# A change to a kernel

A Trainium2 kernel in Tile for eight cores. Each change is traced through the code before it is run; then its result is given, and at the end why.

## The inputs

From the reference program:

~~~python
D_MODEL = 1024
BATCH = 1
SEQ = 1024
DEPTH = 1
DEC_BATCH = 1
DEC_SEQ = 512
PAST_LEN = 128
MIX_WIDTH = D_MODEL
HEAD_DIM = 64
D_FOURIER = MIX_WIDTH // 2
D_LRU = MIX_WIDTH - D_FOURIER
N_FOURIER_HEADS = D_FOURIER // HEAD_DIM
N_LRU_HEADS = D_LRU // HEAD_DIM
D_IN = D_FOURIER + 2 * D_LRU
CONV_WIDTH = 4
CONV_PAD_LEFT = 2
CONV_PAD_RIGHT = CONV_WIDTH - 1 - CONV_PAD_LEFT
LRU_C = 8.0
D_FF = 4 * D_MODEL
N_MOD = 6
EPS = 1e-6
kernel_name = "hybrid_fnet_rglru_adaln_encoder"
_drawn_inputs = setup_float32
def setup_float32(seed: int = 0) -> dict:
    key = jax.random.key(0)
    ks = jax.random.split(key, 24)
    f32 = jnp.float32
    nrm = lambda k, shape, scale: (jax.random.normal(k, shape, f32) * scale).astype(f32)
    a0 = jax.random.uniform(ks[18], (DEPTH, 2, D_LRU), f32, 0.9, 0.999)
    return {
        "x_prompt": nrm(ks[0], (BATCH, SEQ, D_MODEL), 1.0),
        "x_sample": nrm(ks[1], (DEC_BATCH, DEC_SEQ, D_MODEL), 1.0),
        "c_prompt": nrm(ks[2], (BATCH, D_MODEL), 1.0),
        "c_sample": nrm(ks[3], (DEC_BATCH, D_MODEL), 1.0),
        "g_mix": 1.0 + nrm(ks[4], (DEPTH, D_MODEL), 0.02),
        "g_mlp": 1.0 + nrm(ks[5], (DEPTH, D_MODEL), 0.02),
        "w_mod": nrm(ks[6], (DEPTH, D_MODEL, N_MOD * D_MODEL), 0.5 * D_MODEL ** -0.5),
        "b_mod": nrm(ks[7], (DEPTH, N_MOD * D_MODEL), 0.02),
        "w_in": nrm(ks[8], (DEPTH, D_MODEL, D_IN), D_MODEL ** -0.5),
        "w_fourier": nrm(ks[9], (DEPTH, N_FOURIER_HEADS, HEAD_DIM, HEAD_DIM), HEAD_DIM ** -0.5),
        "conv_w": nrm(ks[10], (DEPTH, CONV_WIDTH, D_LRU), 0.5),
        "conv_b": nrm(ks[11], (DEPTH, D_LRU), 0.02),
        "w_rgate": nrm(ks[12], (DEPTH, 2, N_LRU_HEADS, HEAD_DIM, HEAD_DIM), HEAD_DIM ** -0.5),
        "b_rgate": nrm(ks[13], (DEPTH, 2, N_LRU_HEADS, HEAD_DIM), 0.02),
        "w_igate": nrm(ks[14], (DEPTH, 2, N_LRU_HEADS, HEAD_DIM, HEAD_DIM), HEAD_DIM ** -0.5),
        "b_igate": nrm(ks[15], (DEPTH, 2, N_LRU_HEADS, HEAD_DIM), 0.02),
        "lru_lambda": jnp.log(a0) - jnp.log1p(-a0),
        "w_out": nrm(ks[16], (DEPTH, MIX_WIDTH, D_MODEL), MIX_WIDTH ** -0.5),
        "w_ff1": nrm(ks[17], (DEPTH, D_MODEL, D_FF), D_MODEL ** -0.5),
        "w_ff2": nrm(ks[19], (DEPTH, D_FF, D_MODEL), D_FF ** -0.5),
        "g_final": 1.0 + nrm(ks[20], (D_MODEL,), 0.02),
    }
def setup_float32(seed=0):
    import zlib
    import numpy as np
    out = dict(_drawn_inputs(seed))
    spreads = {}
    factors = {'g_mix': 8.0,
     'g_mlp': 18.057,
     'conv_b': 3.863,
     'b_rgate': 23.038,
     'b_igate': 8.0,
     'g_final': 8.049}
    for name, (base, spread) in spreads.items():
        noise = np.random.default_rng([zlib.crc32(name.encode()), seed]).standard_normal(out[name].shape)
        drawn = base * np.exp(spread * noise) if base else spread * noise
        out[name] = __import__('jax').numpy.asarray(drawn.astype(out[name].dtype))
    for name, factor in factors.items():
        out[name] = (out[name] * factor).astype(out[name].dtype)
    return out
def setup_inputs():
    return {k: jnp.asarray(v).astype(jnp.bfloat16) for k, v in setup_float32(0).items()}
~~~

## The kernel

This version passes the check below.

~~~python
import numpy as np
import ml_dtypes
import concourse.bass as bass
from concourse import mybir
from concourse.masks import make_identity
ACT = mybir.ActivationFunctionType
ALU = mybir.AluOpType
BF = mybir.dt.bfloat16
F32 = mybir.dt.float32
EPS = 1e-6
AXES = ("core_a", "core_b", "hbm")
GROUPS = [list(range(8))]
RSQ = ACT.Sqrt
RT2 = float(np.sqrt(2.0))
def input_shard_spec():
    return {
        "x_prompt": (None, AXES, None),
        "x_sample": (None, AXES, None),
        "w_fourier": (None, AXES, None, None),
        "conv_w": (None, None, AXES),
        "conv_b": (None, AXES),
        "w_rgate": (None, None, AXES, None, None),
        "b_rgate": (None, None, AXES, None),
        "w_igate": (None, None, AXES, None, None),
        "b_igate": (None, None, AXES, None),
        "lru_lambda": (None, None, AXES),
    }
def _tables():
    s = np.arange(512)[:, None]
    f = np.concatenate([np.arange(0, 513, 2), np.arange(1, 512, 2)])[None, :]
    ang = 2 * np.pi * ((s * f) % 1024) / 1024
    c = (np.cos(ang) / 32).reshape(4, 128, 513).transpose(1, 0, 2).reshape(128, 2052)
    sn = (np.sin(ang) / 32).reshape(4, 128, 513).transpose(1, 0, 2).copy()
    sn[:, :, 256] = 0.0
    sn = sn.reshape(128, 2052)
    d = np.arange(64)
    a = 2 * np.pi * ((d[:, None] * d[None, :]) % 64) / 64
    c64 = np.concatenate([np.cos(a), np.cos(a), np.sin(a), np.sin(a)], axis=1) / 8
    b = ml_dtypes.bfloat16
    return c.astype(b), sn.astype(b), c64.astype(b), np.eye(128)[::-1].astype(b)
def kernel(tc, ins, outs):
    nc = tc.nc
    pid = nc.partition_id()
    V, S, G, T, SY = nc.vector, nc.scalar, nc.gpsimd, nc.tensor, nc.sync
    np_c, np_s, np_c64, np_j = _tables()
    d_c = nc.inline_tensor(np_c, name="dft_c")
    d_s = nc.inline_tensor(np_s, name="dft_s")
    d_c64 = nc.inline_tensor(np_c64, name="dft_c64")
    d_j = nc.inline_tensor(np_j, name="antiid")
    def after(i, j, sync=True):
        cls = mybir.DependencyClass.Sync if sync else mybir.DependencyClass.NoSync
        tc.add_manual_dep(i.ins, j.ins.name, mybir.DependencyInfo(cls, mybir.DependencyReason.DATA), reason="order")
    from contextlib import ExitStack
    with ExitStack() as es:
        cst = es.enter_context(tc.tile_pool(name="cst", bufs=1))
        big = es.enter_context(tc.tile_pool(name="big", bufs=1))
        def at(name, shape, dt, kb):
            return big.tile(list(shape), dt, name=name, tag=name, offset=int(kb * 1024))
        def ct(name, shape, dt):
            return cst.tile(list(shape), dt, name=name)
        wk = es.enter_context(tc.tile_pool(name="wk", bufs=2))
        psp = es.enter_context(tc.tile_pool(name="psp", bufs=1, space=bass.MemoryType.PSUM))
        NB = {"z": 2, "g": 4, "h": 2}
        def ps(tag="g", shape=(128, 512), dt=F32):
            return psp.tile(list(shape), dt, name="ps_" + tag, tag=tag, bufs=NB[tag])
        xin = [at("xin0", [128, 1024], BF, 44), at("xin1", [64, 1024], BF, 46)]
        cT = ct("cT", [128, 2, 8], BF)
        S.dma_start(out=cT[:, 0, :], in_=ins["c_prompt"][0].rearrange("(p t) -> p t", t=8))
        SY.dma_start(out=xin[1][:], in_=ins["x_sample"][0])
        SY.dma_start(out=xin[0][:], in_=ins["x_prompt"][0])
        SY.dma_start(out=cT[:, 1, :], in_=ins["c_sample"][0].rearrange("(p t) -> p t", t=8))
        wmod1 = at("wmod1", [128, 8, 256], BF, 32)
        wm = ins["w_mod"][0].rearrange("(p t) n -> p t n", t=8)
        S.dma_start(out=wmod1[:], in_=wm[:, :, bass.ds(pid * 256, 256)])
        bmod = ct("bmod", [1, 768], BF)
        SY.dma_start(out=bmod[:, 0:256], in_=ins["b_mod"][:, bass.ds(pid * 256, 256)])
        win = at("win", [128, 8, 192], BF, 104)
        for b in range(3):
            SY.dma_start(out=win[:, :, b * 64:(b + 1) * 64],
                         in_=ins["w_in"][0, :, bass.ds(pid * 64 + b * 512, 64)].rearrange("(t p) c -> p t c", p=128))
        sv = ct("sv", [8, 128], BF)
        gsrc = ct("gsrc", [24, 128], BF)
        c64 = ct("c64", [64, 256], BF)
        wf = ct("wf", [64, 64], BF)
        jj_ = ct("jj", [128, 128], BF)
        wgd = ct("wgd", [128, 2, 64], BF)
        SY.dma_start(out=gsrc[0:8, :], in_=ins["g_mix"][0].rearrange("(t p) -> t p", p=128))
        SY.dma_start(out=gsrc[8:16, :], in_=ins["g_mlp"][0].rearrange("(t p) -> t p", p=128))
        SY.dma_start(out=gsrc[16:24, :], in_=ins["g_final"].rearrange("(t p) -> t p", p=128))
        SY.dma_start(out=c64[:], in_=d_c64[:, :])
        SY.dma_start(out=wf[:], in_=ins["w_fourier"][0, 0])
        SY.dma_start(out=jj_[:], in_=d_j[:, :])
        SY.dma_start(out=bmod[:, 256:768], in_=ins["b_mod"][:, bass.ds(pid * 512 + 2048, 512)])
        V.memset(sv[:], 0.0)
        G.dma_start(out=sv[7:8, :], in_=ins["lru_lambda"].rearrange("o a d -> o (a d)"))
        G.dma_start(out=sv[0:4, 0:64], in_=ins["conv_w"][0])
        G.dma_start(out=sv[4:5, 0:64], in_=ins["conv_b"][:, :])
        G.dma_start(out=sv[5:6, :], in_=ins["b_rgate"][:, :, 0, :].rearrange("o a d -> o (a d)"))
        G.dma_start(out=sv[6:7, :], in_=ins["b_igate"][:, :, 0, :].rearrange("o a d -> o (a d)"))
        SY.dma_start(out=wgd[:, 0, :], in_=ins["w_rgate"][0, :, 0].rearrange("a d e -> (a d) e"))
        SY.dma_start(out=wgd[:, 1, :], in_=ins["w_igate"][0, :, 0].rearrange("a d e -> (a d) e"))
        ident = ct("ident", [128, 128], BF)
        make_identity(nc, ident[:])
        identf = ct("identf", [16, 16], F32)
        make_identity(nc, identf[:])
        identh = ct("identh", [128, 128], BF)
        V.tensor_scalar(identh[:], ident[:], 0.25, None, op0=ALU.mult)
        onesm = ct("onesm", [128, 128], BF)
        V.memset(onesm[:], 1.0 / 1024)
        epsc = ct("epsc", [128, 1], F32)
        V.memset(epsc[:], EPS)
        oneb = ct("oneb", [1, 2], BF)
        V.memset(oneb[:], 1.0)
        CN = [128, 64]
        CS = [slice(0, 128), slice(128, 192)]
        xP = at("xP", [128, 8, 8, 128], BF, 80)
        xS = at("xS", [128, 8, 8, 64], BF, 96)
        yA = [at("yAP", [128, 8, 128], BF, 145), at("yAS", [128, 8, 64], BF, 144)]
        mall1 = at("mall1", [16, 256], F32, 190.5)
        mall2 = at("mall2", [16, 512], F32, 191.5)
        cc_cm = tc.collective(replica_groups=GROUPS, sems=6,
                              shared_outs=[xP[:], xS[:], yA[0][:], yA[1][:], mall1[:], mall2[:]])
        cc = cc_cm.__enter__()
        warm = ct("warm", [128, 1], F32)
        S.activation(warm[:], epsc[:], RSQ)
        ssx = ct("ssx", [128, 2], F32)
        xh = [at("xh0", [128, 1024], BF, 48), at("xh1", [64, 1024], BF, 50)]
        xhT = [at("xhT0", [128, 8, 128], BF, 52), at("xhT1", [128, 8, 64], BF, 54)]
        xo = at("xo", [128, 8, 192], BF, 147)
        modrow1 = ct("modrow1", [2, 256], F32)
        rs_own = {}
        def norm(c):
            n = CN[c]
            if c:
                S.activation(xh[c][:], xin[c][:], ACT.Square, accum_out=ssx[0:n, c:c + 1])
            else:
                V.scalar_tensor_tensor(out=xh[c][:], in0=xin[c][:], scalar=1.0, in1=xin[c][:], op0=ALU.mult, op1=ALU.mult,
                                       accum_out=ssx[0:n, c:c + 1])
            rs_own[c] = S.activation(ssx[0:n, c:c + 1], ssx[0:n, c:c + 1], RSQ, scale=1.0 / 1024, bias=epsc[0:n, :])
            V.reciprocal(ssx[0:n, c:c + 1], ssx[0:n, c:c + 1])
            V.tensor_scalar(xh[c][:], xin[c][:], ssx[0:n, c:c + 1], None, op0=ALU.mult)
        def own(c):
            n = CN[c]
            p = ps("g", (128, 8, n), BF)
            for t in range(8):
                T.transpose(p[:, t, :], xh[c][:, t * 128:(t + 1) * 128], ident[0:n, 0:n])
            V.tensor_copy(xhT[c][:, 0:4], p[:, 0:4])
            (V.tensor_copy if c else (lambda o, i: S.activation(o, i, ACT.Copy)))(xhT[c][:, 4:8], p[:, 4:8])
            dst = (xP, xS)[c]
            return cc.remote_dma_broadcast_einops(dst[:], xhT[c][:], remote_sem=cc.sems[c], repeat="R p t f -> S p R t f")
        norm(1)
        norm(0)
        inc_s = own(1)
        sc = ct("sc", [128, 2, 8], F32)
        i0 = S.activation(sc[:], cT[:], ACT.Tanh, scale=0.5)
        for i in rs_own.values():
            after(i0, i, sync=False)
        cs = ct("cs", [128, 2, 8], F32)
        V.tensor_scalar(cs[:], cT[:], 0.5, None, op0=ALU.mult)
        sil = ct("sil", [128, 2, 8], BF)
        V.scalar_tensor_tensor(out=sil[:], in0=sc[:], scalar=1.0, in1=cs[:], op0=ALU.add, op1=ALU.mult)
        pm = ps("z", (2, 512))
        for t in range(8):
            T.matmul(pm[:, 0:256], lhsT=sil[:, :, t], rhs=wmod1[:, t, :], start=(t == 0), stop=False)
        T.matmul(pm[:, 0:256], lhsT=oneb[:], rhs=bmod[:, 0:256], start=False, stop=True)
        V.tensor_copy(modrow1[:], pm[:, 0:256])
        inc_m1 = cc.remote_dma_broadcast_einops(mall1[:], modrow1[:], remote_sem=cc.sems[2], repeat="R c n -> S (R c) n")
        inc_p = own(0)
        trig_p = cc.last_trigger
        cc.wait_inc(cc.sems[1], inc_s, acquire=[xS[:]])
        cc.wait_inc(cc.sems[2], inc_m1, acquire=[mall1[:]])
        cc.wait_inc(cc.sems[0], inc_p, acquire=[xP[:]])
        for c in (1, 0):
            n = CN[c]
            p = ps("g", (128, 8, n), BF)
            for t in range(8):
                T.transpose(p[:, t, :], xin[c][:, t * 128:(t + 1) * 128], ident[0:n, 0:n])
            S.activation(xo[:, :, CS[c]], p[:], ACT.Copy)
        loads = []
        def wload(out, in_):
            i = SY.dma_start(out=out, in_=in_)
            after(i, trig_p if len(loads) < 3 else loads[-3])
            loads.append(i)
        dft = [at("dftc", [128, 4, 513], BF, 113), at("dfts", [128, 4, 513], BF, 117.125)]
        wload(dft[0][:].rearrange("p a b -> p (a b)"), d_c[:, :])
        wload(dft[1][:].rearrange("p a b -> p (a b)"), d_s[:, :])
        wmod2 = at("wmod2", [128, 8, 512], BF, 181.5)
        for h in range(2):
            wload(wmod2[:, 4 * h:4 * h + 4, :], wm[:, 4 * h:4 * h + 4, bass.ds(pid * 512 + 2048, 512)])
        wout = at("wout", [128, 8, 1024], BF, 64)
        for h in range(2):
            for r in range(2):
                wload(wout[64 * h:64 * h + 64, 4 * r:4 * r + 4],
                      ins["w_out"][0, 512 * h + 256 * r:512 * h + 256 * r + 256, :].rearrange("(r p) n -> p r n", p=64))
        w1 = []
        w1s = ins["w_ff1"][0].rearrange("(t p) n -> p t n", p=128)
        def load_w1(lo, hi):
            for q in range(lo, hi):
                w1.append(at(f"w1_{q}", [128, 8, 256], BF, 4 * q))
                wload(w1[q][:], w1s[:, :, q * 256:(q + 1) * 256])
        load_w1(0, 10)
        V.tensor_copy(sv[0:5, 64:128], sv[0:5, 0:64])
        p_sv = ps("g", (128, 128), BF)
        T.transpose(p_sv[:, 0:8], sv[:], ident[0:8, 0:8])
        svc = ct("svc", [128, 8], F32)
        V.tensor_copy(svc[:], p_sv[:, 0:8])
        p_g = ps("g", (128, 128), BF)
        T.transpose(p_g[:, 0:24], gsrc[:], ident[0:24, 0:24])
        gall = ct("gall", [128, 24], F32)
        V.tensor_copy(gall[:], p_g[:, 0:24])
        dk = ct("dk", [128, 4], F32)
        V.tensor_copy(dk[0:64, :], svc[0:64, 0:4])
        V.tensor_copy(dk[64:128, :], svc[64:128, 0:4][:, ::-1])
        dg = ct("dg", [128, 4, 128], BF)
        for k in range(4):
            V.tensor_scalar(dg[:, k, :], ident[:], dk[:, k:k + 1], None, op0=ALU.mult)
        lab = ct("lab", [128, 4], F32)
        after(S.activation(lab[:, 0:1], svc[:, 7:8], ACT.Abs), i0, sync=False)
        S.activation(lab[:, 1:2], lab[:, 0:1], ACT.Exp, scale=-1.0)
        S.activation(lab[:, 2:3], lab[:, 1:2], ACT.Ln, bias=1.0)
        i2 = S.activation(warm[:], lab[:, 2:3], ACT.Tanh)
        hs = ct("hs", [128, 3], F32)
        V.tensor_scalar(lab[:, 3:4], svc[:, 7:8], -1.0, 0.0, op0=ALU.mult, op1=ALU.max)
        V.tensor_add(lab[:, 3:4], lab[:, 3:4], lab[:, 2:3])
        for k, f in enumerate((-4.0, 4.0, -8.0)):
            V.tensor_scalar(hs[:, k:k + 1], lab[:, 3:4], f, None, op0=ALU.mult)
        hb = ct("hb", [128, 2], F32)
        V.tensor_scalar(hb[:], svc[:, 5:7], 0.5, None, op0=ALU.mult)
        wri = ct("wri", [128, 2, 128], BF)
        V.memset(wri[:], 0.0)
        V.tensor_copy(wri[0:64, :, 0:64], wgd[0:64])
        V.tensor_copy(wri[64:128, :, 64:128], wgd[64:128])
        p_gm = ps("g")
        T.matmul(p_gm[:, 0:64], lhsT=c64[:, 0:128], rhs=wf[:], start=True, stop=True)
        T.matmul(p_gm[:, 64:128], lhsT=c64[:, 64:192], rhs=wf[:], start=True, stop=True)
        T.matmul(p_gm[:, 128:192], lhsT=c64[:, 128:256], rhs=wf[:], start=True, stop=True)
        GE = ct("GE", [128, 3, 128], BF)
        V.memset(GE[:], 0.0)
        for k, (o, sg) in enumerate(((0, 1.0), (128, -1.0), (128, 1.0))):
            V.tensor_scalar(GE[0:64, k, 0:64], p_gm[0:64, o:o + 64], sg, None, op0=ALU.mult)
            V.tensor_scalar(GE[64:128, k, 64:128], p_gm[64:128, o:o + 64], sg * RT2, None, op0=ALU.mult)
        GO = ct("GO", [128, 2, 64], BF)
        for k, sg in enumerate((-1.0, 1.0)):
            V.tensor_copy(GO[0:64, k, :], p_gm[0:64, 64:128])
            V.tensor_scalar(GO[64:128, k, :], p_gm[64:128, 64:128], sg, None, op0=ALU.mult)
        dummy = at("dummy", [128, 512], BF, 60)
        G.memset(dummy[:], 0.0)
        for _ in range(8):
            T.matmul(ps("z")[:], lhsT=ident[:], rhs=dummy[:], start=True, stop=True)
        p_m = ps("g")
        for j in range(2):
            T.transpose(p_m[:, j * 16:(j + 1) * 16], mall1[:, j * 128:(j + 1) * 128], identf[:])
        modT1 = ct("modT1", [128, 16, 2], F32)
        V.tensor_copy(modT1[:].rearrange("p (r j) c -> p j r c", j=2), p_m[:, 0:32].rearrange("p (j r c) -> p j r c", j=2, c=2))
        A1 = ct("A1", [128, 8, 2], F32)
        for c in (1, 0):
            V.scalar_tensor_tensor(out=A1[:, :, c], in0=modT1[:, 8:16, c], scalar=1.0, in1=gall[:, 0:8], op0=ALU.add, op1=ALU.mult)
        wsc = at("wsc", [128, 2, 8, 192], BF, 107)
        for c in (1, 0):
            for t in range(8):
                if c:
                    V.tensor_scalar(wsc[:, c, t, :], win[:, t, :], A1[:, t, c:c + 1], None, op0=ALU.mult)
                else:
                    S.activation(wsc[:, c, t, :], win[:, t, :], ACT.Copy, scale=A1[:, t, c:c + 1])
        xS2 = at("xS2", [128, 4, 8, 128], BF, 56)
        zt = at("zt", [128, 12, 192], BF, 121.25)
        fe = at("fe", [128, 4, 128], BF, 125.75)
        fo = at("fo", [128, 4, 64], BF, 126.75)
        U = [at("U0", [128, 1028], BF, 129), at("U1", [128, 516], BF, 131.0625)]
        ug = at("ug", [128, 1536], BF, 132.125)
        uc = at("uc", [128, 3, 512], BF, 135.125)
        hh = at("hh", [128, 3, 512], BF, 138.125)
        y = [at("yP", [128, 8, 128], BF, 141.125), at("yS", [128, 8, 64], BF, 189.5)]
        for c in range(2):
            L = (1024, 512)[c]
            V.memset(U[c][:, 0:2], 0.0)
            V.memset(U[c][:, L + 1:L + 4], 0.0)
        def z_pair(b):
            p = ps("z")
            for k in range(2):
                j = 2 * b + k
                c = j // 8
                if c:
                    V.tensor_copy(xS2[:, j - 8].rearrange("p t (r f) -> p r t f", r=2), xS[:, 2 * (j - 8):2 * (j - 8) + 2])
                for t in range(8):
                    lt = xP[:, j, t, :] if c == 0 else xS2[:, j - 8, t, :]
                    T.matmul(p[:, k * 192:(k + 1) * 192], lhsT=lt, rhs=wsc[:, c, t, :], start=(t == 0), stop=(t == 7))
            dst = zt[:, 2 * b:2 * b + 2, :].rearrange("p a b -> p (a b)")
            if b % 2:
                S.activation(dst, p[:, 0:384], ACT.Copy)
            else:
                V.tensor_copy(dst, p[:, 0:384])
        chain = {}
        tmpo = {2: (44, 46, 47, 49, 51, 53), 0: (152, 174, 154, 169, 172, 179), 1: (160, 175, 162, 164, 166, 176)}
        def to_channels(q):
            c = q // 2
            p_u, p_g = ps("g"), ps("g")
            for k in range(4):
                j = 4 * q + k
                jr = (7 - j) if c == 0 else (19 - j)
                T.matmul(p_u[0:64, k * 128:(k + 1) * 128], lhsT=zt[:, j, 64:128], rhs=ident[:], start=True, stop=True)
                T.matmul(p_u[64:128, k * 128:(k + 1) * 128], lhsT=zt[:, jr, 64:128], rhs=jj_[:], start=True, stop=True)
                T.matmul(p_g[64:128, k * 128:(k + 1) * 128], lhsT=zt[:, j, 128:192], rhs=ident[:], start=True, stop=True)
            o = 512 * (q % 2)
            S.activation(U[c][0:64, 2 + o:2 + o + 512], p_u[0:64, :], ACT.Identity, bias=bcol[0:64, c:c + 1])
            V.tensor_scalar(U[c][64:128, 1 + o:1 + o + 512], p_u[64:128, :], bcol[64:128, c:c + 1], None, op0=ALU.add)
            S.activation(ug[64:128, q * 512:(q + 1) * 512], p_g[64:128, :], ACT.Identity, bias=bcol[64:128, 4 + c:5 + c])
            gt = at(f"gt{q}", [128, 512], F32, {2: 40, 0: 42, 1: 60}[q])[64:128]
            u = ug[64:128, q * 512:(q + 1) * 512]
            G.tensor_mul(gt, u, u)
            G.tensor_scalar(gt, gt, 0.044715, 1.0, op0=ALU.mult, op1=ALU.add)
            G.tensor_mul(gt, gt, u)
            chain["g", q] = gt
        def lru_gates(q):
            c = q // 2
            o = 512 * (q % 2)
            p_c = ps("g")
            for k in range(4):
                T.matmul(p_c[:], lhsT=dg[:, k, :], rhs=U[c][:, o + k:o + k + 512], start=(k == 0), stop=(k == 3))
            V.tensor_scalar(uc[:, q, :], p_c[:], svc[:, 4:5], None, op0=ALU.add)
            b = tmpo[q]
            thr = at(f"thr{q}", [128, 512], F32, b[0])
            thi = at(f"thi{q}", [128, 512], BF, b[1])
            aa = at(f"aa{q}", [128, 512], F32, b[2])
            a2 = at(f"a2{q}", [128, 512], F32, b[3])
            tl = at(f"tl{q}", [128, 512], F32, b[4])
            gx = at(f"gx{q}", [128, 512], F32, b[5])
            for g, th in enumerate((thr, thi)):
                p_t = ps("g")
                T.matmul(p_t[:], lhsT=wri[:, g, :], rhs=uc[:, q, :], start=True, stop=True)
                i = S.activation(th[:], p_t[:], ACT.Tanh, scale=0.5, bias=hb[:, g:g + 1])
                if q != 2:
                    after(i, chain["sqrt", 2], sync=False)
            S.activation(aa[:], thr[:], ACT.Exp, scale=hs[:, 0:1], bias=hs[:, 0:1])
            if q == 1:
                S.activation(a2[:], thr[:], ACT.Exp, scale=hs[:, 2:3], bias=hs[:, 2:3])
            else:
                G.tensor_mul(a2[:], aa[:], aa[:])
            chain["exp", q] = S.activation(tl[:], thr[:], ACT.Tanh, scale=hs[:, 1:2], bias=hs[:, 1:2])
            V.scalar_tensor_tensor(out=gx[:], in0=thi[:], scalar=1.0, in1=uc[:, q, :], op0=ALU.add, op1=ALU.mult)
            V.scalar_tensor_tensor(out=a2[:], in0=a2[:], scalar=1.0, in1=tl[:], op0=ALU.add, op1=ALU.mult)
            V.tensor_scalar(a2[:], a2[:], 0.0, None, op0=ALU.max)
            chain[q] = (a2, gx, aa)
        def lru_scan(q):
            a2, gx, aa = chain[q]
            i = S.activation(a2[:], a2[:], ACT.Sqrt)
            for k in ((2,) if q == 2 else (0, 1)):
                after(i, chain["exp", k], sync=False)
                after(i, chain["tanh", k], sync=False)
            chain["sqrt", q] = i
            V.tensor_mul(gx[:], gx[:], a2[:])
            init = hh[:, 0, 511:512] if q == 1 else 0.0
            V.tensor_tensor_scan(hh[:, q, :], aa[:], gx[:], init, op0=ALU.mult, op1=ALU.add)
        def gelu(q):
            gt = chain["g", q]
            u = ug[64:128, q * 512:(q + 1) * 512]
            chain["tanh", q] = S.activation(gt, gt, ACT.Tanh, scale=0.7978845608028654)
            G.tensor_scalar(gt, gt, 1.0, None, op0=ALU.add)
            G.tensor_mul(u, gt, u)
        def lru_out(q):
            c = q // 2
            rq = (1, 0, 2)[q]
            p_h = ps("g")
            T.matmul(p_h[64:128, :], lhsT=identh[:, 0:64], rhs=hh[:, q, :], start=True, stop=False)
            T.matmul(p_h[64:128, :], lhsT=identh[:, 64:128], rhs=hh[:, rq, :][:, ::-1], start=False, stop=True)
            f = CN[c]
            ov = y[0][64:128, 4 * q:4 * q + 4, :] if c == 0 else y[1][64:128, :, :]
            V.tensor_mul(ov, p_h[64:128, :].rearrange("p (s f) -> p s f", f=f),
                         ug[64:128, q * 512:(q + 1) * 512].rearrange("p (s f) -> p s f", f=f))
        for b in (4, 5):
            z_pair(b)
        sh1 = ct("sh1", [128, 8, 2], BF)
        V.tensor_copy(sh1[:], modT1[:, 0:8, :])
        p_zb = ps("h")
        for t in range(8):
            T.matmul(p_zb[0:2, 0:192], lhsT=sh1[:, t, :], rhs=win[:, t, :], start=(t == 0), stop=(t == 7))
        zb = ct("zb", [2, 192], F32)
        V.tensor_copy(zb[:], p_zb[0:2, 0:192])
        p_bc = ps("h")
        for k, (o, lo) in enumerate(((64, 0), (64, 64), (0, 0), (0, 64), (128, 64))):
            T.matmul(p_bc[lo:lo + 64, 2 * (k // 2):2 * (k // 2) + 2], lhsT=zb[:, o:o + 64], rhs=identf[0:2, 0:2], start=True, stop=True)
        bcol = ct("bcol", [128, 6], F32)
        V.tensor_copy(bcol[:, 0:4], p_bc[:, 0:4])
        V.tensor_copy(bcol[64:128, 4:6], p_bc[64:128, 4:6])
        to_channels(2)
        lru_gates(2)
        gelu(2)
        lru_scan(2)
        for b in range(4):
            z_pair(b)
        to_channels(0)
        to_channels(1)
        lru_gates(0)
        lru_gates(1)
        uf = zt[:, :, 0:64]
        G.tensor_add(fe[:, :, 0:64], uf[:, 0:4], uf[:, 4:8])
        G.tensor_sub(fo[:], uf[:, 0:4], uf[:, 4:8])
        G.tensor_copy(fe[:, :, 64:128], uf[:, 8:12])
        p_e, p_d = ps("h"), ps("h")
        for k, p in enumerate((p_e, p_d)):
            for j in range(4):
                T.matmul(p[:, 0:257], lhsT=fe[:, j, :], rhs=dft[k][:, j, 0:257], start=(j == 0), stop=(j == 3))
        Eb = at("Eb", [128, 257], BF, 127.25)
        Ob = at("Ob", [128, 257], BF, 127.8125)
        EOb = at("EOb", [128, 256], BF, 128.375)
        S.activation(Eb[:], p_e[:, 0:257], ACT.Copy)
        S.activation(Ob[:], p_d[:, 0:257], ACT.Copy)
        V.scalar_tensor_tensor(out=Eb[0:64, 0:1], in0=bcol[0:64, 2:3], scalar=32.0, in1=p_e[0:64, 0:1], op0=ALU.mult, op1=ALU.add)
        V.scalar_tensor_tensor(out=Eb[64:128, 0:1], in0=bcol[64:128, 3:4], scalar=16.0, in1=p_e[64:128, 0:1], op0=ALU.mult, op1=ALU.add)
        p_o = ps("h")
        for k in range(2):
            for j in range(4):
                T.matmul(p_o[64 * k:64 * k + 64, 0:256], lhsT=fo[:, j, :], rhs=dft[k][:, j, 257:513], start=(j == 0), stop=(j == 3))
        S.activation(EOb[:], p_o[:, 0:256], ACT.Copy)
        p_f, p_r = ps("h"), ps("h")
        T.matmul(p_f[:, 0:256], lhsT=GE[:, 0, :], rhs=Eb[:, 0:256], start=True, stop=False)
        T.matmul(p_f[:, 0:256], lhsT=GE[:, 1, :], rhs=Ob[:, 0:256], start=False, stop=True)
        T.matmul(p_r[:, 0:256], lhsT=GE[:, 0, :], rhs=Eb[:, 1:257][:, ::-1], start=True, stop=False)
        T.matmul(p_r[:, 0:256], lhsT=GE[:, 2, :], rhs=Ob[:, 1:257][:, ::-1], start=False, stop=True)
        V.tensor_copy(y[1][0:64, 0:4, :], p_f[64:128, 0:256].rearrange("p (s f) -> p s f", f=64))
        V.tensor_copy(y[1][0:64, 4:8, :], p_r[64:128, 0:256].rearrange("p (s f) -> p s f", f=64))
        S.activation(y[0][0:64, 0:4, 0:128:2], p_f[0:64, 0:256].rearrange("p (s f) -> p s f", f=64), ACT.Copy)
        S.activation(y[0][0:64, 4:8, 0:128:2], p_r[0:64, 0:256].rearrange("p (s f) -> p s f", f=64), ACT.Copy)
        p_n = ps("h")
        T.matmul(p_n[0:64, 0:256], lhsT=GO[:, 0, :], rhs=EOb[:], start=True, stop=True)
        T.matmul(p_n[0:64, 256:512], lhsT=GO[:, 1, :], rhs=EOb[:, ::-1], start=True, stop=True)
        S.activation(y[0][0:64, :, 1:128:2], p_n[0:64, :].rearrange("p (s f) -> p s f", f=64), ACT.Copy)
        pm2 = ps("z", (2, 512))
        for t in range(8):
            T.matmul(pm2[:], lhsT=sil[:, :, t], rhs=wmod2[:, t, :], start=(t == 0), stop=False)
        T.matmul(pm2[:], lhsT=oneb[:], rhs=bmod[:, 256:768], start=False, stop=True)
        modrow2 = at("modrow2", [2, 512], F32, 48)
        S.activation(modrow2[:], pm2[:], ACT.Copy)
        inc_m2 = cc.remote_dma_broadcast_einops(mall2[:], modrow2[:], remote_sem=cc.sems[3], repeat="R c n -> S (R c) n")
        cc.wait_inc(cc.sems[3], inc_m2, acquire=[mall2[:]])
        p_m2 = ps("g")
        for j in range(4):
            T.transpose(p_m2[:, j * 16:(j + 1) * 16], mall2[:, j * 128:(j + 1) * 128], identf[:])
        modT2 = ct("modT2", [128, 32, 2], F32)
        V.tensor_copy(modT2[:].rearrange("p (r j) c -> p j r c", j=4), p_m2[:, 0:64].rearrange("p (j r c) -> p j r c", j=4, c=2))
        A2 = ct("A2", [128, 8, 2], F32)
        for c in range(2):
            V.scalar_tensor_tensor(out=A2[:, :, c], in0=modT2[:, 16:24, c], scalar=1.0, in1=gall[:, 8:16], op0=ALU.add, op1=ALU.mult)
        def a2a(c):
            inc = cc.remote_dma_broadcast_einops(yA[c][:], y[c][:], remote_sem=cc.sems[4 + c], rearrange="R p S f -> S p R f")
            cc.wait_inc(cc.sems[4 + c], inc, acquire=[yA[c][:]])
        lru_out(2)
        a2a(1)
        gelu(0)
        gelu(1)
        for q in (0, 1):
            lru_scan(q)
        load_w1(10, 16)
        lru_out(0)
        lru_out(1)
        a2a(0)
        wf2 = [at(f"wf2_{q}", [128, 32, 256], BF, 80 + 16 * q) for q in range(4)]
        w2s = ins["w_ff2"][0].rearrange("(f p) n -> p f n", p=128)
        for q in range(4):
            for h in range(4):
                wload(wf2[q][:, 8 * h:8 * h + 8, :], w2s[:, 8 * h:8 * h + 8, q * 256:(q + 1) * 256])
        x1 = [at("x1P", [128, 8, 128], F32, 152), at("x1S", [128, 8, 64], F32, 150)]
        ff = [at("ffP", [128, 32, 128], BF, 160), at("ffS", [128, 32, 64], BF, 156)]
        h2 = [at("h2P", [128, 8, 128], BF, 169), at("h2S", [128, 8, 64], BF, 168)]
        sq = [at("sqP", [128, 8, 128], BF, 172), at("sqS", [128, 8, 64], BF, 171)]
        xg = [at("xgP", [128, 8, 128], BF, 175), at("xgS", [128, 8, 64], BF, 174)]
        r2 = [ct("r2P", [128, 128], F32), ct("r2S", [128, 64], F32)]
        def mix_out(c):
            n = CN[c]
            per = 4
            p_s = ps("h", (128, n))
            for b in range(8 // per):
                p_x = ps("g", (128, per, n))
                ms = range(b * per, (b + 1) * per)
                for m in ms:
                    for r in range(8):
                        T.matmul(p_x[:, m % per, :], lhsT=wout[:, r, m * 128:(m + 1) * 128], rhs=yA[c][:, r, :], start=(r == 0), stop=(r == 7))
                for m in ms:
                    V.scalar_tensor_tensor(out=x1[c][:, m, :], in0=p_x[:, m % per, :], scalar=modT2[:, m, c:c + 1], in1=xo[:, m, CS[c]],
                                           op0=ALU.mult, op1=ALU.add)
                S.activation(sq[c][:, b * per:(b + 1) * per, :], x1[c][:, b * per:(b + 1) * per, :], ACT.Square)
                for m in ms:
                    T.matmul(p_s[:], lhsT=onesm[:], rhs=sq[c][:, m, :], start=(m == 0), stop=(m == 7))
            S.activation(r2[c][:], p_s[:], RSQ, bias=epsc[:])
            V.reciprocal(r2[c][:], r2[c][:])
            for m in range(8):
                t_ = wk.tile([128, n], F32, name="xr", tag=f"xr{c}")
                V.scalar_tensor_tensor(out=t_[:], in0=x1[c][:, m, :], scalar=A2[:, m, c:c + 1], in1=r2[c][:], op0=ALU.mult, op1=ALU.mult)
                S.activation(h2[c][:, m, :], t_[:], ACT.Identity, bias=modT2[:, 8 + m, c:c + 1])
        def ff1(c):
            n = CN[c]
            per = 512 // n
            for b in range(32 // per):
                p_f = ps("z", (128, per, n))
                for k in range(per):
                    f = b * per + k
                    for t in range(8):
                        T.matmul(p_f[:, k, :], lhsT=w1[f // 2][:, t, (f % 2) * 128:(f % 2) * 128 + 128], rhs=h2[c][:, t, :],
                                 start=(t == 0), stop=(t == 7))
                rl = wk.tile([128, per, n], BF, name="rl", tag="rl")
                S.activation(rl[:], p_f[:], ACT.Relu)
                V.tensor_mul(ff[c][:, b * per:(b + 1) * per, :], rl[:], rl[:])
        for c in (1, 0):
            mix_out(c)
            ff1(c)
        pq = [ps("z"), ps("z")]
        po = [ps("h", (128, 1024), BF), ps("h", (64, 1024), BF)]
        pend = []
        def flush():
            while pend:
                pend.pop(0)()
        def ff2(c, q):
            n = CN[c]
            for k in range(2):
                m = 2 * q + k
                p_x = ps("g", (128, n))
                for f in range(32):
                    T.matmul(p_x[:], lhsT=wf2[q][:, f, k * 128:(k + 1) * 128], rhs=ff[c][:, f, :], start=(f == 0), stop=(f == 31))
                V.scalar_tensor_tensor(out=x1[c][:, m, :], in0=p_x[:], scalar=modT2[:, 24 + m, c:c + 1], in1=x1[c][:, m, :],
                                       op0=ALU.mult, op1=ALU.add)
                S.activation(sq[c][:, m, :], x1[c][:, m, :], ACT.Square)
                V.tensor_scalar(xg[c][:, m, :], x1[c][:, m, :], gall[:, 16 + m:17 + m], None, op0=ALU.mult)
                flush()
                def tail(c=c, n=n, m=m):
                    T.transpose(po[c][:, m * 128:(m + 1) * 128], xg[c][:, m, :], ident[:])
                    T.matmul(pq[c][0:n, 0:1], lhsT=sq[c][:, m, :], rhs=onesm[:, 0:1], start=(m == 0), stop=(m == 7))
                pend.append(tail)
        rf = ct("rf", [128, 2], F32)
        yo = [at("yo0", [128, 1024], BF, 177), at("yo1", [64, 1024], BF, 179)]
        def fin(c):
            flush()
            n = CN[c]
            S.activation(rf[0:n, c:c + 1], pq[c][0:n, 0:1], RSQ, bias=epsc[0:n, :])
            V.reciprocal(rf[0:n, c:c + 1], rf[0:n, c:c + 1])
            V.tensor_scalar(yo[c][:, 0:512], po[c][:, 0:512], rf[0:n, c:c + 1], None, op0=ALU.mult)
            S.activation(yo[c][:, 512:1024], po[c][:, 512:1024], ACT.Copy, scale=rf[0:n, c:c + 1])
        for c, q in ((0, 0), (1, 0), (0, 1), (1, 1), (1, 2), (1, 3)):
            ff2(c, q)
        fin(1)
        for q in (2, 3):
            ff2(0, q)
        fin(0)
        cc_cm.__exit__(None, None, None)
        ya = [at("ya0", [128, 8, 1024], BF, 0), at("ya1", [64, 8, 1024], BF, 16)]
        with tc.collective(replica_groups=GROUPS, shared_outs=[ya[0][:], ya[1][:]], sems=2) as c2:
            for c in (1, 0):
                inc = c2.remote_dma_broadcast_einops(ya[c][:], yo[c][:], remote_sem=c2.sems[c], repeat="R p f -> S p R f")
                c2.wait_inc(c2.sems[c], inc, acquire=[ya[c][:]])
                SY.dma_start(out=outs[c][0].rearrange("(r p) f -> p r f", p=CN[c]), in_=ya[c][:])
~~~

## The check

Each version is built for the chip and then run in the instruction-level simulator with its race detector on. The run must end, and the outputs must be finite and agree with the reference within bounds. A version can fail by a data race, a semaphore race, a deadlock, NaN or inf, wrong values, a read of memory that it has not written, or a refusal by the build. The simulator fills memory that was never written with NaN and refuses most reads of bytes that still belong to an earlier tile. Tile gives a tile its slot at its first write; tiles of one tag take their slots in the order in which the code first writes them, while other ready work may be reordered; a deadlock over slots is found when the kernel is built. The race detector takes semaphore waits and drains, with what follows from them, as order. Queue order serves between TensorE's matmuls and transposes, except in the row-tile case below; on another engine it does not order a compute instruction's write after an earlier compute instruction's read, whatever the distance. It also counts as data races, when nothing orders them, two engines on one PSUM bank and 32-partition quadrant, reads included; two matmuls from different row tiles of one tiling mode into one bank and quadrant; and two Pool instructions in which different Q7 cores both read or both write the same 16 partitions, the cores being counted from each operand's start partition. A wait on an engine's compute instruction covers its earlier compute instructions. Most reads of SBUF or PSUM bytes last written under another tensor's name are refused, padding included.

## Change 1, to the kernel above

~~~diff
--- before.py
+++ after.py
@@ -63,15 +63,19 @@
         NB = {"z": 2, "g": 4, "h": 2}
         def ps(tag="g", shape=(128, 512), dt=F32):
             return psp.tile(list(shape), dt, name="ps_" + tag, tag=tag, bufs=NB[tag])
+        epsc = ct("epsc", [128, 1], F32)
+        V.memset(epsc[:], EPS)
+        warm = ct("warm", [128, 1], F32)
+        i_w = S.activation(warm[:], epsc[:], RSQ)
         xin = [at("xin0", [128, 1024], BF, 44), at("xin1", [64, 1024], BF, 46)]
         cT = ct("cT", [128, 2, 8], BF)
-        S.dma_start(out=cT[:, 0, :], in_=ins["c_prompt"][0].rearrange("(p t) -> p t", t=8))
         SY.dma_start(out=xin[1][:], in_=ins["x_sample"][0])
         SY.dma_start(out=xin[0][:], in_=ins["x_prompt"][0])
-        SY.dma_start(out=cT[:, 1, :], in_=ins["c_sample"][0].rearrange("(p t) -> p t", t=8))
         wmod1 = at("wmod1", [128, 8, 256], BF, 32)
         wm = ins["w_mod"][0].rearrange("(p t) n -> p t n", t=8)
-        S.dma_start(out=wmod1[:], in_=wm[:, :, bass.ds(pid * 256, 256)])
+        SY.dma_start(out=wmod1[:], in_=wm[:, :, bass.ds(pid * 256, 256)])
+        after(S.dma_start(out=cT[:, 0, :], in_=ins["c_prompt"][0].rearrange("(p t) -> p t", t=8)), i_w, sync=False)
+        after(S.dma_start(out=cT[:, 1, :], in_=ins["c_sample"][0].rearrange("(p t) -> p t", t=8)), i_w, sync=False)
         bmod = ct("bmod", [1, 768], BF)
         SY.dma_start(out=bmod[:, 0:256], in_=ins["b_mod"][:, bass.ds(pid * 256, 256)])
         win = at("win", [128, 8, 192], BF, 104)
@@ -107,8 +111,6 @@
         V.tensor_scalar(identh[:], ident[:], 0.25, None, op0=ALU.mult)
         onesm = ct("onesm", [128, 128], BF)
         V.memset(onesm[:], 1.0 / 1024)
-        epsc = ct("epsc", [128, 1], F32)
-        V.memset(epsc[:], EPS)
         oneb = ct("oneb", [1, 2], BF)
         V.memset(oneb[:], 1.0)
         CN = [128, 64]
@@ -121,14 +123,12 @@
         cc_cm = tc.collective(replica_groups=GROUPS, sems=6,
                               shared_outs=[xP[:], xS[:], yA[0][:], yA[1][:], mall1[:], mall2[:]])
         cc = cc_cm.__enter__()
-        warm = ct("warm", [128, 1], F32)
-        S.activation(warm[:], epsc[:], RSQ)
         ssx = ct("ssx", [128, 2], F32)
         xh = [at("xh0", [128, 1024], BF, 48), at("xh1", [64, 1024], BF, 50)]
         xhT = [at("xhT0", [128, 8, 128], BF, 52), at("xhT1", [128, 8, 64], BF, 54)]
         xo = at("xo", [128, 8, 192], BF, 147)
         modrow1 = ct("modrow1", [2, 256], F32)
-        rs_own = {}
+        rs_own, last_tr = {}, {}
         def norm(c):
             n = CN[c]
             if c:
@@ -143,7 +143,7 @@
             n = CN[c]
             p = ps("g", (128, 8, n), BF)
             for t in range(8):
-                T.transpose(p[:, t, :], xh[c][:, t * 128:(t + 1) * 128], ident[0:n, 0:n])
+                last_tr[c] = T.transpose(p[:, t, :], xh[c][:, t * 128:(t + 1) * 128], ident[0:n, 0:n])
             V.tensor_copy(xhT[c][:, 0:4], p[:, 0:4])
             (V.tensor_copy if c else (lambda o, i: S.activation(o, i, ACT.Copy)))(xhT[c][:, 4:8], p[:, 4:8])
             dst = (xP, xS)[c]
@@ -161,7 +161,8 @@
         V.scalar_tensor_tensor(out=sil[:], in0=sc[:], scalar=1.0, in1=cs[:], op0=ALU.add, op1=ALU.mult)
         pm = ps("z", (2, 512))
         for t in range(8):
-            T.matmul(pm[:, 0:256], lhsT=sil[:, :, t], rhs=wmod1[:, t, :], start=(t == 0), stop=False)
+            i = T.matmul(pm[:, 0:256], lhsT=sil[:, :, t], rhs=wmod1[:, t, :], start=(t == 0), stop=False)
+            after(i, last_tr[1], sync=False)
         T.matmul(pm[:, 0:256], lhsT=oneb[:], rhs=bmod[:, 0:256], start=False, stop=True)
         V.tensor_copy(modrow1[:], pm[:, 0:256])
         inc_m1 = cc.remote_dma_broadcast_einops(mall1[:], modrow1[:], remote_sem=cc.sems[2], repeat="R c n -> S (R c) n")
@@ -179,25 +180,27 @@
         loads = []
         def wload(out, in_):
             i = SY.dma_start(out=out, in_=in_)
-            after(i, trig_p if len(loads) < 3 else loads[-3])
+            after(i, trig_p if len(loads) < 4 else loads[-4])
             loads.append(i)
         dft = [at("dftc", [128, 4, 513], BF, 113), at("dfts", [128, 4, 513], BF, 117.125)]
-        wload(dft[0][:].rearrange("p a b -> p (a b)"), d_c[:, :])
-        wload(dft[1][:].rearrange("p a b -> p (a b)"), d_s[:, :])
+        for k in range(2):
+            wload(dft[0][:, 2 * k:2 * k + 2].rearrange("p a b -> p (a b)"), d_c[:, k * 1026:(k + 1) * 1026])
+            wload(dft[1][:, 2 * k:2 * k + 2].rearrange("p a b -> p (a b)"), d_s[:, k * 1026:(k + 1) * 1026])
         wmod2 = at("wmod2", [128, 8, 512], BF, 181.5)
-        for h in range(2):
-            wload(wmod2[:, 4 * h:4 * h + 4, :], wm[:, 4 * h:4 * h + 4, bass.ds(pid * 512 + 2048, 512)])
+        for h in range(4):
+            wload(wmod2[:, 2 * h:2 * h + 2, :], wm[:, 2 * h:2 * h + 2, bass.ds(pid * 512 + 2048, 512)])
         wout = at("wout", [128, 8, 1024], BF, 64)
         for h in range(2):
-            for r in range(2):
-                wload(wout[64 * h:64 * h + 64, 4 * r:4 * r + 4],
-                      ins["w_out"][0, 512 * h + 256 * r:512 * h + 256 * r + 256, :].rearrange("(r p) n -> p r n", p=64))
+            for r in range(4):
+                wload(wout[64 * h:64 * h + 64, 2 * r:2 * r + 2],
+                      ins["w_out"][0, 512 * h + 128 * r:512 * h + 128 * r + 128, :].rearrange("(r p) n -> p r n", p=64))
         w1 = []
         w1s = ins["w_ff1"][0].rearrange("(t p) n -> p t n", p=128)
         def load_w1(lo, hi):
             for q in range(lo, hi):
                 w1.append(at(f"w1_{q}", [128, 8, 256], BF, 4 * q))
-                wload(w1[q][:], w1s[:, :, q * 256:(q + 1) * 256])
+                for h in range(2):
+                    wload(w1[q][:, 4 * h:4 * h + 4], w1s[:, 4 * h:4 * h + 4, q * 256:(q + 1) * 256])
         load_w1(0, 10)
         V.tensor_copy(sv[0:5, 64:128], sv[0:5, 0:64])
         p_sv = ps("g", (128, 128), BF)
@@ -243,7 +246,7 @@
         for k, sg in enumerate((-1.0, 1.0)):
             V.tensor_copy(GO[0:64, k, :], p_gm[0:64, 64:128])
             V.tensor_scalar(GO[64:128, k, :], p_gm[64:128, 64:128], sg, None, op0=ALU.mult)
-        dummy = at("dummy", [128, 512], BF, 60)
+        dummy = at("dummy", [128, 512], BF, 36)
         G.memset(dummy[:], 0.0)
         for _ in range(8):
             T.matmul(ps("z")[:], lhsT=ident[:], rhs=dummy[:], start=True, stop=True)
@@ -332,10 +335,7 @@
                 if q != 2:
                     after(i, chain["sqrt", 2], sync=False)
             S.activation(aa[:], thr[:], ACT.Exp, scale=hs[:, 0:1], bias=hs[:, 0:1])
-            if q == 1:
-                S.activation(a2[:], thr[:], ACT.Exp, scale=hs[:, 2:3], bias=hs[:, 2:3])
-            else:
-                G.tensor_mul(a2[:], aa[:], aa[:])
+            (G if q == 2 else V).tensor_mul(a2[:], aa[:], aa[:])
             chain["exp", q] = S.activation(tl[:], thr[:], ACT.Tanh, scale=hs[:, 1:2], bias=hs[:, 1:2])
             V.scalar_tensor_tensor(out=gx[:], in0=thi[:], scalar=1.0, in1=uc[:, q, :], op0=ALU.add, op1=ALU.mult)
             V.scalar_tensor_tensor(out=a2[:], in0=a2[:], scalar=1.0, in1=tl[:], op0=ALU.add, op1=ALU.mult)
@@ -355,8 +355,7 @@
             gt = chain["g", q]
             u = ug[64:128, q * 512:(q + 1) * 512]
             chain["tanh", q] = S.activation(gt, gt, ACT.Tanh, scale=0.7978845608028654)
-            G.tensor_scalar(gt, gt, 1.0, None, op0=ALU.add)
-            G.tensor_mul(u, gt, u)
+            V.scalar_tensor_tensor(out=u, in0=gt, scalar=1.0, in1=u, op0=ALU.add, op1=ALU.mult)
         def lru_out(q):
             c = q // 2
             rq = (1, 0, 2)[q]
@@ -385,16 +384,14 @@
         to_channels(2)
         lru_gates(2)
         gelu(2)
-        lru_scan(2)
         for b in range(4):
             z_pair(b)
         to_channels(0)
         to_channels(1)
-        lru_gates(0)
-        lru_gates(1)
+        lru_scan(2)
         uf = zt[:, :, 0:64]
-        G.tensor_add(fe[:, :, 0:64], uf[:, 0:4], uf[:, 4:8])
-        G.tensor_sub(fo[:], uf[:, 0:4], uf[:, 4:8])
+        V.tensor_add(fe[:, :, 0:64], uf[:, 0:4], uf[:, 4:8])
+        V.tensor_sub(fo[:], uf[:, 0:4], uf[:, 4:8])
         G.tensor_copy(fe[:, :, 64:128], uf[:, 8:12])
         p_e, p_d = ps("h"), ps("h")
         for k, p in enumerate((p_e, p_d)):
@@ -425,6 +422,15 @@
         T.matmul(p_n[0:64, 0:256], lhsT=GO[:, 0, :], rhs=EOb[:], start=True, stop=True)
         T.matmul(p_n[0:64, 256:512], lhsT=GO[:, 1, :], rhs=EOb[:, ::-1], start=True, stop=True)
         S.activation(y[0][0:64, :, 1:128:2], p_n[0:64, :].rearrange("p (s f) -> p s f", f=64), ACT.Copy)
+        def a2a_send(c):
+            inc = cc.remote_dma_broadcast_einops(yA[c][:], y[c][:], remote_sem=cc.sems[4 + c], rearrange="R p S f -> S p R f")
+            cc.wait_inc(cc.sems[4 + c], inc, acquire=[yA[c][:]])
+        lru_out(2)
+        a2a_send(1)
+        lru_gates(0)
+        lru_gates(1)
+        gelu(0)
+        gelu(1)
         pm2 = ps("z", (2, 512))
         for t in range(8):
             T.matmul(pm2[:], lhsT=sil[:, :, t], rhs=wmod2[:, t, :], start=(t == 0), stop=False)
@@ -441,24 +447,17 @@
         A2 = ct("A2", [128, 8, 2], F32)
         for c in range(2):
             V.scalar_tensor_tensor(out=A2[:, :, c], in0=modT2[:, 16:24, c], scalar=1.0, in1=gall[:, 8:16], op0=ALU.add, op1=ALU.mult)
-        def a2a(c):
-            inc = cc.remote_dma_broadcast_einops(yA[c][:], y[c][:], remote_sem=cc.sems[4 + c], rearrange="R p S f -> S p R f")
-            cc.wait_inc(cc.sems[4 + c], inc, acquire=[yA[c][:]])
-        lru_out(2)
-        a2a(1)
-        gelu(0)
-        gelu(1)
         for q in (0, 1):
             lru_scan(q)
         load_w1(10, 16)
         lru_out(0)
         lru_out(1)
-        a2a(0)
+        a2a_send(0)
         wf2 = [at(f"wf2_{q}", [128, 32, 256], BF, 80 + 16 * q) for q in range(4)]
         w2s = ins["w_ff2"][0].rearrange("(f p) n -> p f n", p=128)
         for q in range(4):
-            for h in range(4):
-                wload(wf2[q][:, 8 * h:8 * h + 8, :], w2s[:, 8 * h:8 * h + 8, q * 256:(q + 1) * 256])
+            for h in range(8):
+                wload(wf2[q][:, 4 * h:4 * h + 4, :], w2s[:, 4 * h:4 * h + 4, q * 256:(q + 1) * 256])
         x1 = [at("x1P", [128, 8, 128], F32, 152), at("x1S", [128, 8, 64], F32, 150)]
         ff = [at("ffP", [128, 32, 128], BF, 160), at("ffS", [128, 32, 64], BF, 156)]
         h2 = [at("h2P", [128, 8, 128], BF, 169), at("h2S", [128, 8, 64], BF, 168)]
~~~

### Trace

1. The diff, in order:
   - `epsc`, `warm` and the Sqrt warm-up move to the top. `wmod1` goes from the ACT queue to SP. Both `cT` loads go to ACT behind `i_w`.
   - `last_tr` is recorded in `own`, and the `pm` matmuls get a NoSync edge to `last_tr[1]`.
   - `wload` depth goes from 3 to 4. `dft`, `wmod2`, `wout`, `w1` and `wf2` are loaded in smaller pieces.
   - `dummy` moves from 60 to 36 KiB.
   - `a2` for q=1 becomes `aa*aa`; q=0 and q=1 use VectorE. `gelu` fuses two Pool ops into one VectorE op.
   - `lru_scan(2)` moves after `to_channels(1)`. `fe[:, :, 0:64]` and `fo` move to VectorE.
   - `lru_out(2)` and the sample all-to-all come before `lru_gates(0/1)`, `gelu(0/1)` and the second modulation broadcast.

2. Top block. `epsc` is written by `V.memset` before `i_w` reads it, and `norm` and later code read it under the same name. `warm` is written again later by the Tanh, as before. `cT[:, 0, :]` and `cT[:, 1, :]` are disjoint and both are written before `sc` and `cs` read them. The edge from `i_w` to the loads points forward on one engine. This closes.

3. Transpose edge. `own(1)` runs before the `pm` loop, so `last_tr[1]` exists. The loop variable `i` is not read later under its old meaning: `i0` is separate, and `after(..., i0)` still names the Tanh. The transposes need `xh[1]` and not `pm`, so no cycle arises.

4. Split loads, by bytes covered.
   - `dft`: k=0 fills j=0,1 from columns 0:1026, k=1 fills j=2,3 from 1026:2052, and 2·513 = 1026.
   - `wmod2`: h=0..3 covers t=0:2 to 6:8.
   - `wout`: first trip h=0, r=0 takes rows 0:128, which is 2 groups of 64, into slots 0:2. Last trip h=1, r=3 takes rows 896:1024 into slots 6:8 of partitions 64:128. This matches the old mapping 512h + 64·slot.
   - `w1`: two halves of 4. `wf2`: 8 pieces of 4 make 32.

   Every byte is written under its own name. Loads 0..3 hang on `trig_p`, and load 4 on load 0; all edges point backwards in the list.

5. `dummy` at 36. It has 512 bf16, which is 1024 bytes, so it spans 36..37 KiB. `wmod1` is 8·256·2 = 4096 bytes, 32..36, so the two only touch. `w1_9` sits at 36..40 and its load is traced earlier, in `load_w1(0, 10)`. Question: does `w1_9` take the bytes first, so that `dummy` must wait for `ff1` while `ff1`'s "z" tiles wait behind the dummy matmuls' "z" tiles? That would be a deadlock.

6. Testing it. A slot is taken at the first write. `G.memset(dummy[:], 0.0)` has no data input, and its bytes are free from the start.
   - Loads before `w1_9`: 4 of dft, 4 of wmod2, 8 of wout and 18 of w1 make 34. `w1_9`'s first half is load 34, behind load 30, back to load 2, and then `trig_p`, which itself follows norm, transposes and a broadcast.
   - About 9·0.5 + 4 = 8.5 MiB must land first. At the Trainium skill's DMA ceiling of roughly 436 GB/s that is about 20 µs after `trig_p`.

   The memset is ready tens of microseconds earlier on the Pool queue, and the two tiles have different tags, so the order of same-tag writes does not bind them. `dummy` therefore takes 36..37 first, and `w1_9` waits for its release.

7. Is that wait free of a cycle? The dummy matmuls need `ident`, `dummy` and two "z" slots. The tile before them in tag "z" is `pm`, which needs `wmod1`, `sil` and `bmod`, and none of these needs `w1_9`. After eight matmuls the bytes are released and `w1_9` is written in full before `ff1` reads it. No cycle follows. A scheduler ordering by code position alone would reverse it, which remains the residual risk.

8. `a2` and `gelu`. `aa = exp(hs0*(thr+1))` and hs2 is twice hs0, so `aa*aa` equals the removed Exp. All operands are SBUF and F32, and start at partition 0. The `gelu` line computes (gt+1)·u, the same as the two Pool ops. `gt` and `u` both start at partition 64, one quadrant, so the unequal-quadrant hang that the Trainium skill describes for VectorE is not met. ACT's Tanh result reaches VectorE through Tile's dependency.

9. Reordered LRU. `lru_scan(2)` needs `chain["exp", 2]` and `chain["tanh", 2]`, both set by `lru_gates(2)` and `gelu(2)`. `lru_gates(0/1)` reads `chain["sqrt", 2]`, set before. `lru_scan(0/1)` asks for tanh and exp of 0 and 1; both gates and both gelus now precede. No key is missing and no edge points backwards.

10. PSUM tags. "g" order is now two tiles of `to_channels(2)`, the gates of 2, two tiles each of `to_channels(0)` and `to_channels(1)`, `p_h` of `lru_out(2)`, six gate tiles, `p_m2`, then `p_h` of 0 and 1. `p_h(2)` needs `hh[:, 2]`, from the Sqrt that precedes the later gate Tanhs; it never needs a later "g" tile. "h" order is unchanged up to `p_n`. `pm2` follows `z_pair(3)` in "z".

11. SBUF overlaps after the move. `modrow2` at 48..50 overlaps `aa2` (47..49) and `a22` (49..51). Both end at `lru_scan(2)`, earlier in code. The 0/1 temporaries at 152..181 stay below `wmod2` at 181.5. `fe` is written by VectorE on columns 0:64 and by Pool on 64:128, disjoint.

12. Collective order. All cores now send `yS` on `sems[5]` and then `mall2` on `sems[3]`. Each semaphore keeps one send and one wait. `y[1]` is complete: partitions 0:64 come from `p_f` and `p_r`, 64:128 from `lru_out(2)`. `yA` and `mall2` remain in `shared_outs`. No increment can satisfy another's wait.

13. Weighing. The riskiest new access is `dummy` inside the bytes of `w1_9`. It is closed by slot-at-first-write, together with `after(i, trig_p if len(loads) < 4 else loads[-4])`, which holds `w1_9` back. If that order went the other way, the failure would be a deadlock at build. All else closes, so a pass is the likelier forecast.

Verdict before the run: it passes the check (chance of passing: 66 in 100).

### Result

The version deadlocked.

~~~text
concourse.bass_interp.DeadlockException: Deadlock detected!
Tile dummy_359 (needed by I-360, InstMemset from kernel.py::250) is waiting for a slot of tag 'dummy' (without tag= or offset=, a tile's tag is its name) of pool 'big' (bufs=1); live tiles on the bytes of that tag's free slots: w1_9_305.
If tiles on the same bytes must be live at the same time, give one of them other bytes, for example with offset= or a larger ring window.
Core 0, ins I-362, InstMatmult from kernel.py::252 deadlocked waiting for instruction I-360, InstMemset from kernel.py::250 to complete in instruction I-362
Core 0, ins I-364, InstMatmult from kernel.py::252 deadlocked waiting for instruction I-360, InstMemset from kernel.py::250 to complete in instruction I-364
Core 0, ins I-364, InstMatmult from kernel.py::252 deadlocked waiting for instruction I-362, InstMatmult from kernel.py::252 to start in instruction I-364
Core 0, ins I-366, InstMatmult from kernel.py::252 deadlocked waiting for instruction I-364, InstMatmult from kernel.py::252 to start in instruction I-366
Core 0, ins I-372, InstMatmult from kernel.py::252 deadlocked waiting for instruction I-360, InstMemset from kernels/t
~~~

## Trying a fix

Dummy_359, needed by memset I-360, waits while w1_9_305 holds its bytes. `dummy` at 36 needs 512·2 = 1024 bytes, 36..37 KiB; `w1_9` fills 36..40. Step 5 raised this, but step 6 judged by readiness: Tile keeps first writes of overlapping offset tiles in program order, and `load_w1(0, 10)` precedes the memset. `w1_9` is released only after `ff1`, whose "z" tiles follow those of the dummy matmuls, which need the memset. The `dummy` line set it off; the message's end is cut. A repair needs 1 KiB that no earlier tile holds that long. 55..56 qualifies: `xhT1` and `gx2` end at 55, `xS2` starts at 56, and `w1_13` (52..56) is written later. This also keeps `dummy` off 60, where it would overlap `xS2` and `gt1`.

~~~diff
--- before.py
+++ after.py
@@ -247,5 +247,5 @@
             V.tensor_copy(GO[0:64, k, :], p_gm[0:64, 64:128])
             V.tensor_scalar(GO[64:128, k, :], p_gm[64:128, 64:128], sg, None, op0=ALU.mult)
-        dummy = at("dummy", [128, 512], BF, 36)
+        dummy = at("dummy", [128, 512], BF, 55)
         G.memset(dummy[:], 0.0)
         for _ in range(8):
~~~

At 55..56 the memset has no earlier tile on its bytes, so the eight matmuls can run and `z_pair` follows. `w1_13` waits for the dummy matmuls, which need nothing it supplies, so no new cycle arises. The overlaps of the reordered LRU temporaries, `modrow2`, `gt1` and the later weight tiles all follow program order. The remaining risk is a race or a slot fault in the reordered part that the deadlock hid; no printed line shows one. Chance of passing: 88 in 100.

The patched version passed the check.

The build now completes and the run agrees with the reference, so moving `dummy` to 55 removes the wait for `w1_9`; the patched version was not run on a chip. It cures the fault and keeps the rest of change 1. `w1_13` gains a wait for the dummy matmuls, though `gx2` holds parts of the same range later anyway. Writing `dummy` above `load_w1(0, 10)` would be another place to mend; no run tested it.

## Why change 1 failed

The deciding rule is Tile's: where tiles placed by offset overlap, their first writes keep program order, and each waits for the last use of the tiles written earlier on its bytes. By the stated check, a deadlock over slots is found in the build. Before the change `dummy` stood at 60, where `xS2`, `gt1` and `w1_15` are all written further down the code, so its memset waited for no earlier tile.

On a chip. The build stops while the instructions are being ordered, so no program exists and nothing reaches a chip.

The trace in hindsight. Step 5 asked the right question, and its sketch of the cycle through the "z" tiles was right. Step 6 closed it wrongly: "`dummy` therefore takes 36..37 first". It assumed that the bytes go to the write that is ready first on the chip, with about 20 µs of loads before `w1_9`. Program order decides between overlapping offset tiles, and the different tags that step 6 names do not change that.

Step 7's "No cycle follows" is therefore false. It tested what precedes the dummy matmuls in tag "z". It named `ff1` as a later reader in the assumed order, not as the work whose end releases `w1_9`. The order by code position that it left as a residual risk is the one that holds for these two tiles.

The 34 earlier loads do total about 8.5 MiB, but step 6's "must land first" overstates the edges: load 34 waits for load 30 and its chain, so loads 31 to 33, 0.75 MiB, may still be in flight. Neither figure decides the case. Step 13 repeats the wrong closure: the edge that it quotes holds the `w1_9` load behind `trig_p` and earlier loads, not behind the memset. The trace named no second fault, and the patched version showed none in the check.

To carry over. When a change moves a tile's `offset=`, list every tile whose bytes it now meets and take their first writes in program order, instead of estimating which would run first. If one is written earlier in the code and its last use must itself wait for the moved tile, by a shared tag as here or by any other dependency, the two form a deadlock.
